# A change to a kernel

A Trainium2 kernel in Tile. Each change is traced through the code before it is run; then its result is given, and at the end why.

## The inputs

From the reference program:

~~~python
D_MODEL = 1024
BATCH = 1
SEQ = 512
DEPTH = 1
EPS = 1e-6
ROPE_THETA = 10000.0
NEG_INF = -1e30
SWA_HEADS = 8
SWA_KV_HEADS = 2
SWA_GROUP = SWA_HEADS // SWA_KV_HEADS
SWA_HEAD_DIM = 64
SWA_WINDOW = 128
SWA_BLOCK = 128
MLA_HEADS = 8
MLA_Q_RANK = 256
MLA_KV_RANK = 128
MLA_NOPE_DIM = 64
MLA_ROPE_DIM = 32
MLA_V_DIM = 64
MLA_QK_DIM = MLA_NOPE_DIM + MLA_ROPE_DIM
MLA_Q_BLOCK = 128
SWA_WIDTH = SWA_HEADS * SWA_HEAD_DIM
MLA_WIDTH = MLA_HEADS * MLA_V_DIM
MIX_WIDTH = SWA_WIDTH + MLA_WIDTH
IN_SIZES = (SWA_HEADS * SWA_HEAD_DIM,
            SWA_KV_HEADS * SWA_HEAD_DIM,
            SWA_KV_HEADS * SWA_HEAD_DIM,
            MLA_Q_RANK,
            MLA_KV_RANK,
            MLA_ROPE_DIM)
IN_WIDTH = int(sum(IN_SIZES))
IN_SPLITS = tuple(int(v) for v in np.cumsum(IN_SIZES)[:-1])
PEER_HEADS = 8
PEER_N_KEYS = 128
PEER_EXPERTS = PEER_N_KEYS * PEER_N_KEYS
PEER_QUERY_DIM = 256
PEER_HALF_DIM = PEER_QUERY_DIM // 2
PEER_TOPK = 16
PEER_TOKEN_BLOCK = 128
def setup_inputs(seed=0):
    out = dict(first_inputs(seed))
    for name, value in second_inputs(seed + 1).items():
        if name != "x":
            out[name + "_2"] = value
    return out
def setup_inputs(seed=0):
    import zlib
    import numpy as np
    out = dict(_drawn_inputs(seed))
    spreads = {}
    factors = {'b_ada': 2.761,
     'swa_sink': 8.0,
     'mla_q_norm': 8.0,
     'mla_kv_norm': 4.559,
     'out_norm_swa': 11.55,
     'out_norm_mla': 4.627,
     'final_norm': 2.718,
     'q_norm_g_2': 8.0,
     'k_norm_g_2': 8.0,
     'pool_b_2': 6.041,
     'pool_scale_2': 10.798,
     'norm2_g_2': 5.328}
    for name, (base, spread) in spreads.items():
        noise = np.random.default_rng([zlib.crc32(name.encode()), seed]).standard_normal(out[name].shape)
        drawn = base * np.exp(spread * noise) if base else spread * noise
        out[name] = __import__('jax').numpy.asarray(drawn.astype(out[name].dtype))
    for name, factor in factors.items():
        out[name] = (out[name] * factor).astype(out[name].dtype)
    return out
~~~

## The kernel

This version passes the check below. Parts that the changes do not touch are left out, as marked.

~~~python
from contextlib import ExitStack
import numpy as np
import concourse.bass as bass
import concourse.tile as tile
from concourse import mybir
from concourse._compat import with_exitstack
FT = mybir.dt.float32
FR = mybir.dt.float32r
F16 = mybir.dt.float16
BF = mybir.dt.bfloat16
I32 = mybir.dt.int32
U32 = mybir.dt.uint32
AF = mybir.ActivationFunctionType
OP = mybir.AluOpType
AX = mybir.AxisListType
PSUM = bass.MemoryType.PSUM
P = 128
S = 512
D = 1024
NB = S // P
KD = D // P
EPS = 1e-6
NEG = -1e30
LOWEST = -3.0e38
FF = 2816
NF = FF // P
THETA = 10000.0
TD = S - P
CH = (44, 42, 42)
RING = 65
GS = 8
GU = 16
GSCALE = 4096.0
WR, WH, SD = 4, 5, 2
RB = 1
ACT_OJ = 3
SH_BUILD, SH_EARLY, SH_MID, SH_LATE = 1.0, 1.0, 3.0, 3.0
V_BADA = 0
V_QN = 48
V_KVN = 50
V_ON = 51
V_N1 = 59
V_QG = 67
V_KG = 68
V_PB = 69
V_PS = 73
V_N2 = 77
V_SINK = 85
NVEC = 93
C_ID, C_RS, C_RM, C_RA, C_BD, C_MASK = 0, 128, 256, 384, 512, 640
NCONST = 640 + 384
class Stream:
    def __init__(self, nc, pool):
        self.nc, self.pool, self.items, self.out, self.raw = nc, pool, [], {}, {}
        self.d = self.s = 0
    def add(self, key, src, dest=None, lo=None):
        self.items.append((key, src, dest, lo))
    def _load(self):
        key, src, _, _ = self.items[self.d]
        n = src.shape[1]
        raw = self.pool.tile([P, 512], FT, name=f"wr{self.d}", tag="wr", bufs=WR)
        self.nc.sync.dma_start(raw[:, :n], src)
        self.raw[self.d] = raw[:, :n]
        self.d += 1
    def _split(self):
# ... lines 66 to 71 left out
        if dest is None:
            hi = self.pool.tile([P, 512], FR, name=f"wh{i}", tag="wh", bufs=WH)[:, :n]
            lo = self.pool.tile([P, 512], FR, name=f"wl{i}", tag="wl", bufs=WH)[:, :n]
        else:
            hi, lo = dest()
        self.nc.scalar.activation(hi, raw, AF.Copy)
        (lo_eng or self.nc.vector).tensor_tensor(lo, raw, hi.bitcast(FT), op=OP.subtract)
        self.out[key] = (hi, lo)
        self.s += 1
    def fill(self):
        while self.d < min(self.s + WR, len(self.items)):
            self._load()
    def upto(self, key, ahead=SD):
        i = next(n for n, it in enumerate(self.items) if it[0] == key)
        while self.s <= min(i + ahead, len(self.items) - 1):
            if self.items[self.s][2] is not None and self.s > i:
                break
            self._split()
        self.fill()
    def get(self, key, ahead=SD):
        self.upto(key, ahead)
        return self.out.pop(key)
@with_exitstack
def body(ctx, tc, a):
    nc = tc.nc
    V, A, G, T = nc.vector, nc.scalar, nc.gpsimd, nc.tensor
    def pool(st, name, bufs=1, side="left", **kw):
        return st.enter_context(tc.tile_pool(name=name, bufs=bufs, side=side, reuse_waits="tile", **kw))
    def psum(st, name, bufs=8):
        return pool(st, name, bufs, space=PSUM)
    keep = pool(ctx, "keep")
    small = pool(ctx, "small", 4)
    wst = pool(ctx, "wst")
    xd = nc.dram_tensor("x_mid", (S, D), FT, kind="Internal").ap()
    vec = keep.tile([P, NVEC], FT, name="vec")
    con = keep.tile([P, NCONST - 384], FT, name="con")
    ident = con[:, C_ID:C_ID + P]
    mod = keep.tile([P, 48], FT, name="mod")
    ones = keep.tile([P, 1], FT, name="ones")
    V.memset(ones, 1.0)
    ws = Stream(nc, wst)
    def rstd(ss, n, inv, nm):
        t = small.tile([P, n], FT, name=f"rs_t{nm}", tag=f"rs_t{n}")
        V.tensor_scalar(t, ss, inv, EPS, op0=OP.mult, op1=OP.add)
        return rsqrt(t, n, nm)
    def rsqrt(t, n, nm):
        r = small.tile([P, n], FT, name=f"rs_r{nm}", tag=f"rs_r{n}")
        u = small.tile([P, n], FT, name=f"rs_u{nm}", tag=f"rs_u{n}")
        V.tensor_scalar(u.bitcast(I32), t.bitcast(I32), 1, None, op0=OP.arith_shift_right)
        V.tensor_scalar(r.bitcast(I32), u.bitcast(I32), -1.0, float(0x5F3759DF), op0=OP.mult, op1=OP.add)
        for _ in range(3):
            V.tensor_mul(u, r, r)
            V.scalar_tensor_tensor(u, u, -0.5, t, op0=OP.mult, op1=OP.mult)
            V.scalar_tensor_tensor(r, u, 1.5, r, op0=OP.add, op1=OP.mult)
        return r
    def mm3(out, lh, ll, rh, rl, start, stop):
        T.matmul(out, lh, rh, start=start, stop=False)
        T.matmul(out, lh, rl, start=False, stop=False)
        T.matmul(out, ll, rh, start=False, stop=stop)
    def lin(pt, w, kt, o, xh, xl):
        for k in range(kt):
            wh, wl = w[k // 4]
            c = slice(k % 4 * P, (k % 4 + 1) * P)
            mm3(pt[:, o], wh[:, c], wl[:, c], xh(k), xl(k), k == 0, k == kt - 1)
    ALL = slice(0, S)
    def mod_row(ps, tag, row, c0, nm):
        for k0 in range(0, KD, 2):
            pt = ps.tile([P, 2 * P], FT, name=f"{nm}{k0}", tag=tag)
            for k in range(k0, k0 + 2):
                T.matmul(pt[:, (k - k0) * P:(k - k0 + 1) * P],
                         mod[:, c0 + k:c0 + k + 1].to_broadcast([P, P]), ident, start=True, stop=True)
            A.activation(row[:, k0 * P:(k0 + 2) * P], pt, AF.Copy)
    def transposed(pl, ps, xn, dst, gain, bias, nm, lo_eng=None, tag="ps"):
        for k0 in range(0, KD, 4):
            pt = ps.tile([P, 4, P], FT, name=f"{nm}pt{k0}", tag=tag)
            for k in range(4):
                T.transpose(pt[:, k], xn[:, (k0 + k) * P:(k0 + k + 1) * P], ident)
            t = pl.tile([P, 4, P], FT, name=f"{nm}t{k0}", tag="nt", bufs=2)
            for k in range(4):
                if bias is None:
                    V.tensor_scalar(t[:, k], pt[:, k], gain(k0 + k), None, op0=OP.mult)
                elif k % 2:
                    A.activation(t[:, k], pt[:, k], AF.Identity, scale=gain(k0 + k), bias=bias(k0 + k))
                else:
                    V.tensor_scalar(t[:, k], pt[:, k], gain(k0 + k), bias(k0 + k), op0=OP.mult, op1=OP.add)
            h, l = dst(k0)
            A.activation(h, t, AF.Copy)
            (lo_eng or V).tensor_tensor(l, t, h.bitcast(FT), op=OP.subtract)
    def attend(pl, ps, qf, kf, vf, pairs, scale, nm, done, mask=None, sink=None):
        units = [(j, b, e) for j in range(len(pairs)) for b in range(NB) for e in range(2)]
        st = {}
        def keys(b):
            return (max(b - 1, 0), min(b + 2, NB)) if mask is not None else (0, NB)
        def scores(u):
            j, b, e = units[u]
            h = pairs[j][e]
            k0, k1 = keys(b)
            n = (k1 - k0) * P
            sc = ps.tile([P, 512], FT, name=f"{nm}sc{u}", tag="sc", bufs=4)
# ... lines 171 to 180 left out
        def soft_max(u):
            s = st[u]
            h = pairs[units[u][0]][units[u][2]]
            mx = small.tile([P, 1], FT, name=f"{nm}mx{u}", tag="mx")
            V.tensor_reduce(mx, s["sc"][:, :s["n"]], axis=AX.X, op=OP.max)
            s["nm"] = small.tile([P, 1], FT, name=f"{nm}nm{u}", tag="nm")
            if sink is None:
                V.tensor_scalar(s["nm"], mx, -scale, None, op0=OP.mult)
            else:
                V.tensor_scalar(mx, mx, scale, sink[:, h:h + 1], op0=OP.mult, op1=OP.max)
                V.tensor_scalar(s["nm"], mx, -1.0, None, op0=OP.mult)
        def soft_exp(u):
            s = st[u]
            h = pairs[units[u][0]][units[u][2]]
            s["p"] = pl.tile([P, 512], FT, name=f"{nm}p{u}", tag="pp", bufs=5)
            s["rs"] = small.tile([P, 2], FT, name=f"{nm}rs{u}", tag="rs", bufs=6)
            A.activation(s["p"][:, :s["n"]], s["sc"][:, :s["n"]], AF.Exp, bias=s["nm"], scale=scale,
                         accum_out=s["rs"][:, 0:1])
            if sink is not None:
                A.activation(s["rs"][:, 1:2], sink[:, h:h + 1], AF.Exp, bias=s["nm"])
        def soft_norm(u):
            s = st[u]
            if sink is not None:
                V.tensor_add(s["rs"][:, 0:1], s["rs"][:, 0:1], s["rs"][:, 1:2])
            V.reciprocal(s["rs"][:, 0:1], s["rs"][:, 0:1])
            G.tensor_scalar(s["p"][:, :s["n"]], s["p"][:, :s["n"]], s["rs"][:, 0:1], None, op0=OP.mult)
        def flip(u):
            s = st[u]
            s["pt"] = ps.tile([P, 512], FT, name=f"{nm}pt{u}", tag="pt", bufs=2)
            for c in range(0, s["n"], P):
                T.transpose(s["pt"][:, c:c + P], s["p"][:, c:c + P], ident)
        def evac(u):
            s = st[u]
            s["pT"] = pl.tile([P, 512], FT, name=f"{nm}pT{u}", tag="pT", bufs=4)
            if u % 3 == 0:
                V.tensor_copy(s["pT"][:, :s["n"]], s["pt"][:, :s["n"]])
            else:
                A.activation(s["pT"][:, :s["n"]], s["pt"][:, :s["n"]], AF.Copy)
        po = {}
        def values(u):
            j, b, _ = units[u]
            if b == 0:
                po[j] = ps.tile([P, S], FT, name=f"{nm}po{j}", tag="po", bufs=2)
            k0, k1 = keys(b)
            for kt in range(k0, k1):
                for e in range(2):
                    T.matmul(po[j][e * 64:(e + 1) * 64, b * P:(b + 1) * P], vf(kt, pairs[j][e]),
                             st[u + e]["pT"][:, (kt - k0) * P:(kt - k0 + 1) * P], start=kt == k0, stop=kt == k1 - 1)
            if b == NB - 1:
                done(j, po.pop(j))
            del st[u], st[u + 1]
        n = len(units)
        for u in range(-3, n + 2):
            if u + 3 < n:
# ... lines 235 to 247 left out
            yield
    def run(*gens):
        for g in gens:
            for _ in g:
                pass
    def rope(pl, ps, raw, rot, cos, sin, nm, rows=slice(0, P), tag="ps"):
        pr = ps.tile([P, S], FT, name=f"{nm}pr", tag=tag)
        T.matmul(pr, con[:, rot:rot + P], raw, start=True, stop=True)
        t = pl.tile([P, S], FT, name=f"{nm}rt", tag="rt", bufs=RB)
        u = pl.tile([P, S], FT, name=f"{nm}ru", tag="ru", bufs=RB)
        G.tensor_tensor(u[rows], raw[rows], cos[rows], op=OP.mult)
        V.tensor_mul(t[rows], pr[rows], sin[rows])
        V.tensor_add(t[rows], t[rows], u[rows])
        return t
# ... lines 262 to 273 left out
    def add_rows(key, src, ks):
        for k in ks:
            for n in range(2):
                cl = slice(n * 512, (n + 1) * 512)
                ws.add((key, k, n), src[k * P:(k + 1) * P, cl],
                       dest=lambda k=k, cl=cl: (wo[key, k][0][:, cl], wo[key, k][1][:, cl]))
    def rows_tiles(pl, key, ks):
        for k in ks:
            wo[key, k] = [pl.tile([P, D], FR, name=f"{key}{k}{c}") for c in "hl"]
    def take_rows(key, k):
        for n in range(2):
            ws.get((key, k, n), 0)
# ... lines 286 to 289 left out
    AHEAD = RING - CH[0]
    def add_u(b):
        for c in range(2):
            ws.add(("u", b, c), a["uT"][b][:, c * 512:(c + 1) * 512])
# ... lines 294 to 313 left out
    x = pool(rx, "x", side="right").tile([P, NB, D], FT, name="x")
    rm = ExitStack()
    mixT = pool(rm, "mixT", side="right").tile([P, 2, KD, S], FR, name="mixT")
# ... lines 317 to 321 left out
    cs = pa.tile([P, D], FT, name="cs")
    nc.scalar.dma_start(cs, a["c"].to_broadcast([P, D]))
    for b in range(NB):
        nc.sync.dma_start(x[:, b], a["x"][b * P:(b + 1) * P, :])
    nc.scalar.dma_start(vec, a["vecs"])
    nc.scalar.dma_start(con, a["consts"][:, :NCONST - 384])
    A.activation(cs, cs, AF.Silu)
    tabs = pq.tile([P, 2, S], FT, name="tabs")
    tabm = pa.tile([P, 3, S], FT, name="tabm")
    maskf = pq.tile([P, 384], FT, name="maskf")
# ... lines 332 to 334 left out
    maskb = pq.tile([P, 384], BF, name="maskb")
    identb = pq.tile([P, P], BF, name="identb")
    qs = pq.tile([P, 2, 4, S], FR, name="qs")
    ks = pq.tile([P, 2, S], FR, name="ks")
    va = pa.tile([P, NB, P], FT, name="va")
    def ada_dma(pl, m, eng, bufs):
        wa = pl.tile([P, D], FT, name=f"wa{m}", tag="wa", bufs=bufs)
        eng.dma_start(wa, a["w_adaT"][m * P:(m + 1) * P, :])
        return wa
    with ExitStack() as s1:
        p1 = pool(s1, "p1")
        pb = pool(s1, "pb", 2)
# ... lines 347 to 349 left out
        qa23["t"] = p0.tile([P, 2, KD, 256], FR, name="qa23")
        xnT = p0.tile([P, KD, S], FT, name="xnT")
        ss = small.tile([P, NB], FT, name="ss1", tag="ss4")
        for b in range(NB):
            sq = p0.tile([P, D], BF, name=f"sq1{b}", tag="xn", bufs=1)
# ... lines 355 to 357 left out
        for b in range(NB):
            xn = p0.tile([P, D], FT, name=f"xn{b}", tag="xn", bufs=1)
            V.tensor_scalar(xn, x[:, b], r1[:, b:b + 1], None, op0=OP.mult)
            for k0 in range(0, KD, 4):
                pt = ps.tile([P, 4, P], FT, name=f"xpt{b}_{k0}", tag="ps")
# ... lines 363 to 366 left out
        acc = [ps.tile([P, 512], FT, name=f"acc1{i}", tag="ps") for i in range(8)]
        for k in range(KD):
# ... lines 369 to 371 left out
            for m in (k, k + 8):
                w = was.pop(m)
                V.scalar_tensor_tensor(w, w, 1.0, cs, op0=OP.mult, op1=OP.mult, accum_out=mod[:, m:m + 1])
            V.tensor_add(mod[:, k:k + 9:8], mod[:, k:k + 9:8], vec[:, V_BADA + k:V_BADA + k + 9:8])
            V.tensor_scalar(mod[:, k + 8:k + 9], mod[:, k + 8:k + 9], 1.0, None, op0=OP.add)
            t = p0.tile([P, S], FT, name=f"h1{k}", tag="ht", bufs=2)
            V.tensor_scalar(t, xnT[:, k], mod[:, k + 8:k + 9], mod[:, k:k + 1], op0=OP.mult, op1=OP.add)
            A.activation(hT[:, k], t, AF.Copy)
            G.tensor_tensor(hl[:, k], t, hT[:, k].bitcast(FT), op=OP.subtract)
            w0 = ws.get(("in", k, 0), 1)
            w1 = ws.get(("in", k, 1), 1)
# ... lines 383 to 391 left out
        def raw_copy(pt, nm):
            raw = pb.tile([P, S], FT, name=nm, tag="raw", bufs=3)
            A.activation(raw, pt, AF.Copy)
            return raw
        def q_split(t, hi, lo, rows=slice(0, P)):
            A.activation(hi, t[rows], AF.Copy)
            G.tensor_tensor(lo, t[rows], hi.bitcast(FT), op=OP.subtract)
        raw_kr = raw_copy(acc[4], "rawkr")
        raw_ka = raw_copy(acc[5], "rawka")
        qa = {}
        for i in (2, 3):
            qa[i] = ps.tile([P, S], FT, name=f"qa{i}", tag="ps")
# ... lines 404 to 406 left out
            if i == 2:
                lss = small.tile([P, 2, NB], FT, name="lss", tag="lss")
                lj = pb.tile([P, 256], BF, name="lj", tag="lj", bufs=1)
# ... lines 410 to 412 left out
                lt = small.tile([P, 2, NB], FT, name="lt", tag="lt")
# ... lines 414 to 416 left out
                lat = p1.tile([P, NB, 384], FT, name="lat")
# ... lines 418 to 421 left out
        lT = p1.tile([P, 2, 3, S], FR, name="lT")
        for f in (2, 0, 1):
            pt = ps.tile([P, S], FT, name=f"lpt{f}", tag="ps")
            for b in range(NB):
                T.transpose(pt[:, b * P:(b + 1) * P], lat[:, b, f * P:(f + 1) * P], ident)
            g = vec[:, V_QN + f:V_QN + f + 1]
            A.activation(lT[:, 0, f], pt, AF.Copy, scale=g)
            V.scalar_tensor_tensor(lT[:, 1, f], pt, g, lT[:, 0, f].bitcast(FT), op0=OP.mult, op1=OP.subtract)
        s0.close()
        qm = pool(rp, "qm", side="right").tile([P, 8, S], FT, name="qm")
        vm = pool(rp, "vm", side="right").tile([P, NB, 512], FT, name="vm")
        pada = pool(rp, "pada", side="right")
        km = pool(rp, "km", side="right").tile([P, 8, S], FT, name="km")
        t = rope(pb, ps, raw_ka, C_RS, tabs[:, 0], tabs[:, 1], "ka")
        q_split(t, ks[:, 0], ks[:, 1])
        raws = {0: raw_copy(acc[6], "rawq0")}
        for i in range(4):
# ... lines 439 to 442 left out
            if i == 0:
                t = rope(pb, ps, raw_kr, C_RM, tabm[:, 1], tabm[:, 2], "kr", rows=slice(64, P))
                for h in range(8):
                    G.tensor_copy(km[64:, h], t[64:])
        for h in range(8):
            if h % 2 == 0:
                w = ws.get(("qup", h // 2))
            pt = ps.tile([P, S], FT, name=f"qu{h}", tag="ps")
# ... lines 451 to 453 left out
        for h in range(8):
            if h % 4 == 0:
                w = ws.get(("kup", h // 4))
            pt = ps.tile([P, S], FT, name=f"kup{h}", tag="ps")
            c = slice(h % 4 * P, (h % 4 + 1) * P)
            mm3(pt, w[0][:, c], w[1][:, c], lT[:, 0, 2], lT[:, 1, 2], True, True)
            A.activation(km[:64, h], pt[:64], AF.Copy)
        w = ws.get(("vup",))
        for b in range(NB):
            pt = ps.tile([P, 512], FT, name=f"vup{b}", tag="ps")
# ... lines 464 to 471 left out
    sums = small.tile([P, 2, NB], FT, name="sums", tag="sums")
    def attn_done(half, pc1):
        sq = pc1.tile([P, 4, S], FT, name=f"osq{half}", tag="osq")
        def done(j, po):
            f = 4 * half + j
            g = vec[:, V_ON + f:V_ON + f + 1]
            A.activation(mixT[:, 0, f], po, AF.Copy, scale=g)
            V.scalar_tensor_tensor(mixT[:, 1, f], po, g, mixT[:, 0, f].bitcast(FT), op0=OP.mult, op1=OP.subtract)
            A.activation(sq[:, j], po, AF.Square)
            if j == 3:
                pt = ps.tile([P, NB], FT, name=f"oss{half}", tag="po", bufs=2)
                for b in range(NB):
                    for i in range(4):
                        T.matmul(pt[:, b:b + 1], sq[:, i, b * P:(b + 1) * P], ones, start=i == 0, stop=i == 3)
                V.tensor_copy(sums[:, half], pt)
        return done
    def ada_rest(pl, ms, nm, bufs=2):
        prev = None
        if bufs == 1:
            for m in ms:
                w = ada_dma(pl, m, nc.gpsimd, 1)
                yield
                G.tensor_tensor(w, w, cs, op=OP.mult)
                yield
                A.activation(w, w, AF.Copy, accum_out=mod[:, m:m + 1])
                yield
            return
        for m in list(ms) + [None]:
            if m is not None:
                w = ada_dma(pl, m, nc.gpsimd, bufs)
                yield
            if prev is not None:
                G.tensor_tensor(prev[1], prev[1], cs, op=OP.mult)
                yield
                A.activation(prev[1], prev[1], AF.Copy, accum_out=mod[:, prev[0]:prev[0] + 1])
            if m is not None:
                prev = (m, w)
            yield
    def zip_run(main, side, every=1):
        n = 0
        for _ in main:
            n += 1
            if n % every == 0:
                next(side, None)
    ada = ada_rest(pada, range(16, 40), "a")
    zip_run(attend(pc, ps, lambda h: (qs[(h // 4) * 64:(h // 4) * 64 + 64, 0, h % 4],
# ... lines 518 to 520 left out
                   [(j, j + 4) for j in range(4)], 64 ** -0.5, "sw", attn_done(0, pc1),
                   mask=(identb, maskb), sink=vec[:, V_SINK:V_SINK + 8]), ada)
    fa.close()
    rq.close()
# ... lines 525 to 529 left out
    def wo_loads():
        for k in range(4):
            for n in range(2):
                for _ in range(3):
                    yield
                ws.get(("wo", k, n), 0)
    wol = wo_loads()
    def both():
        while True:
            next(wol, None)
            next(ada, None)
            yield
    zip_run(attend(pc, ps, lambda h: (qm[:, h], None), lambda h: (km[:, h], None),
                   lambda kt, h: vm[:, kt, h * 64:(h + 1) * 64],
                   [(2 * j, 2 * j + 1) for j in range(4)], 96 ** -0.5, "ml", attn_done(1, pc1)), both())
    run(wol, ada)
    V.tensor_add(mod[:, 16:40], mod[:, 16:40], vec[:, V_BADA + 16:V_BADA + 40])
    V.tensor_scalar(mod[:, 32:40], mod[:, 32:40], 1.0, None, op0=OP.add)
    orr = rstd(sums.rearrange("p a b -> p (a b)"), 8, 1.0 / 512, "orr")
    fa.close()
# ... lines 550 to 555 left out
    ga = pd1.tile([P, D], FT, name="ga")
    mod_row(ps, "ps", ga, 16, "ga")
    rows_tiles(pd1, "wo", range(4, 8))
    for half in range(2):
        for b in range(NB):
# ... lines 561 to 563 left out
            for n in range(2):
                cl = slice(n * 512, (n + 1) * 512)
                pt = ps.tile([P, 512], FT, name=f"wo{half}{b}{n}", tag="ps")
# ... lines 567 to 570 left out
                t = pd.tile([P, 512], FT, name=f"wot{half}{b}{n}", tag="wot")
# ... lines 572 to 582 left out
    hD = pk.tile([P, 2, KD, TD], FR, name="hD")
    hn = pk.tile([P, D], FT, name="hn")
    gw0 = pk.tile([P, P], FT, name="gw0")
    idx = pk.tile([P, P], I32, name="idx")
    iT = pk.tile([P, 2, TD], F16, name="iT")
    iTn = pk.tile([P, TD], FT, name="iTn")
    gp = pk.tile([P, TD, 2], F16, name="gp")
    ioth = pk.tile([P, P], F16, name="ioth")
    s1 = ExitStack()
    p1 = pool(s1, "pe1")
    pb = pool(s1, "pe", 2)
    ps = psum(s1, "pse")
    iotf = p1.tile([P, P], FT, name="iotf")
    G.iota(iotf, pattern=[[1, P]], base=0, channel_multiplier=0, allow_small_or_imprecise_dtypes=True)
    V.tensor_copy(ioth, iotf)
    h0 = p1.tile([P, 2, KD, P], FR, name="h0")
    gw = p1.tile([P, NB, P], FT, name="gw")
    ix = p1.tile([P, 2, NB, P], FT, name="ix")
    with ExitStack() as s2:
        pn = pool(s2, "pn", 2)
        for b in range(NB):
            sq = pn.tile([P, D], BF, name=f"sq2{b}", tag="sq", bufs=1)
            ss = small.tile([P, 1], FT, name=f"ss2{b}", tag="nss")
            A.activation(sq, x[:, b], AF.Square, accum_out=ss)
            r = rstd(ss, 1, 1.0 / D, f"n2{b}")
            xn = pn.tile([P, D], FT, name=f"xn2{b}", tag="xn")
            V.tensor_scalar(xn, x[:, b], r, None, op0=OP.mult)
            def dst(k0, b=b):
                if b == 0:
                    return h0[:, 0, k0:k0 + 4], h0[:, 1, k0:k0 + 4]
                c = slice((b - 1) * P, b * P)
                return hD[:, 0, k0:k0 + 4, c], hD[:, 1, k0:k0 + 4, c]
            transposed(pn, ps, xn, dst, lambda k: mod[:, 32 + k:33 + k], lambda k: mod[:, 24 + k:25 + k], f"n2{b}", G)
        ws.upto(("qy", 0, 1), 0)
        for k0 in range(0, KD, 4):
            pt = ps.tile([P, 4, P], FT, name=f"hn{k0}", tag="ps")
            t = pn.tile([P, 4, P], FT, name=f"hs{k0}", tag="hs")
# ... lines 620 to 625 left out
    ring = pool(rg, "ring", side="right").tile([P, RING, TD], FT, name="ring")
    qps = {}
    def query(m):
        w = [ws.get(("qy", m, c)) for c in range(2)]
        qps[m] = ps.tile([P, S], FT, name=f"qp{m}", tag="ps")
        lin(qps[m], w, KD, slice(0, P), lambda k: h0[:, 0, k], lambda k: h0[:, 1, k])
        lin(qps[m], w, KD, slice(P, S), lambda k: hD[:, 0, k], lambda k: hD[:, 1, k])
    def level1(m, top, tif):
        q = m % 2
        qy = pb.tile([P, S], FT, name=f"qy{m}", tag="qy")
        A.activation(qy, qps.pop(m), AF.Copy)
        if m + 1 < 16:
            query(m + 1)
        sk = pb.tile([P, P], FT, name=f"sk{m}", tag="sk")
        nc.scalar.dma_start(sk, a["subT"][:, m * P:(m + 1) * P])
        p2 = ps.tile([P, NB, P], FT, name=f"sco{m}", tag="ps")
        for b in range(NB):
            T.matmul(p2[:, b], qy[:, b * P:(b + 1) * P], sk, start=True, stop=True)
        sc = pb.tile([P, NB, P], FT, name=f"scs{m}", tag="scs", bufs=2)
        A.activation(sc, p2, AF.Copy)
        ti = pb.tile([P, NB, 16], U32, name=f"tpi{m}", tag="tpi")
        for b in range(NB):
            V.max(out=top[:, b, q, 0:8], in_=sc[:, b])
            V.max_index(out=ti[:, b, 0:8], in_max=top[:, b, q, 0:8], in_values=sc[:, b])
            V.match_replace(out=sc[:, b], in_to_replace=top[:, b, q, 0:8], in_values=sc[:, b], imm_value=LOWEST)
            V.max(out=top[:, b, q, 8:16], in_=sc[:, b])
            V.max_index(out=ti[:, b, 8:16], in_max=top[:, b, q, 8:16], in_values=sc[:, b])
        V.tensor_copy(tif[:, :, q], ti)
    def level2(h, top, tif):
        cand = pb.tile([P, NB, 80], FT, name=f"cand{h}", tag="cand")
        V.tensor_tensor(cand[:, :, 0:16], top[:, :, 0, 0:1].to_broadcast([P, NB, 16]), top[:, :, 1, :], op=OP.add)
        V.tensor_tensor(cand[:, :, 16:72].rearrange("p b (u w) -> p b u w", w=8),
                        top[:, :, 0, 1:8, None].to_broadcast([P, NB, 7, 8]),
                        top[:, :, 1, None, 0:8].to_broadcast([P, NB, 7, 8]), op=OP.add)
        V.tensor_tensor(cand[:, :, 72:80], top[:, :, 0, 8:16], top[:, :, 1, 0:1].to_broadcast([P, NB, 8]), op=OP.add)
        best = pb.tile([P, NB, 16], FT, name=f"best{h}", tag="best")
        pos = pb.tile([P, NB, 16], U32, name=f"pos{h}", tag="pos")
        for b in range(NB):
            V.max(out=best[:, b, 0:8], in_=cand[:, b])
            V.max_index(out=pos[:, b, 0:8], in_max=best[:, b, 0:8], in_values=cand[:, b])
            V.match_replace(out=cand[:, b], in_to_replace=best[:, b, 0:8], in_values=cand[:, b], imm_value=LOWEST)
            V.max(out=best[:, b, 8:16], in_=cand[:, b])
            V.max_index(out=pos[:, b, 8:16], in_max=best[:, b, 8:16], in_values=cand[:, b])
        sh = [P, NB, 16]
        pf = pb.tile(sh, FT, name=f"pf{h}", tag="pf")
        V.tensor_copy(pf, pos)
        t1 = pb.tile(sh, FT, name=f"t1{h}", tag="t1")
        V.tensor_scalar(t1, pf, 8.0, 0.0, op0=OP.subtract, op1=OP.max)
        ti = pb.tile(sh, I32, name=f"ti{h}", tag="ti")
        V.tensor_copy(ti, t1)
        V.tensor_scalar(ti, ti, 3, None, op0=OP.arith_shift_right)
        a1 = pb.tile(sh, FT, name=f"a1{h}", tag="a1")
        V.tensor_copy(a1, ti)
        V.tensor_scalar(t1, pf, 16.0, -8.0, op0=OP.is_ge, op1=OP.mult)
        V.tensor_add(t1, t1, pf)
        V.scalar_tensor_tensor(t1, a1, -8.0, t1, op0=OP.mult, op1=OP.add)
        V.tensor_scalar(pf, pf, 72.0, 0.0, op0=OP.subtract, op1=OP.max)
        V.tensor_add(a1, a1, pf)
        V.tensor_sub(t1, t1, pf)
        hs = slice(h * 16, (h + 1) * 16)
        ge = pb.tile(sh, FT, name=f"ge{h}", tag="ge")
        V.tensor_tensor(ge, best, best[:, :, 0:1].to_broadcast(sh), op=OP.subtract)
        A.activation(ge, ge, AF.Exp)
        for q, w in ((0, a1), (1, t1)):
            for k0, n in ((0, 8), (8, 16)):
                eq = pb.tile([P, NB, 8, n], FT, name=f"eq{h}_{q}_{k0}", tag="eq", bufs=3)
                V.tensor_tensor(eq, w[:, :, k0:k0 + 8, None].to_broadcast([P, NB, 8, n]),
                                iotf[:, None, None, 0:n].to_broadcast([P, NB, 8, n]), op=OP.is_equal)
                G.tensor_tensor(eq, eq, tif[:, :, q, None, 0:n].to_broadcast([P, NB, 8, n]), op=OP.mult)
                flush(2)
                eqs.append((ix[:, q, :, h * 16 + k0:h * 16 + k0 + 8], eq))
        gs = pb.tile([P, NB], FT, name=f"gs{h}", tag="gs")
        V.tensor_reduce(gs, ge, axis=AX.X, op=OP.add)
        V.reciprocal(gs, gs)
        V.tensor_tensor(gw[:, :, hs], ge, gs[:, :, None].to_broadcast(sh), op=OP.mult)
    eqs = []
    def flush(n=0):
        while len(eqs) > n:
            o, e = eqs.pop(0)
            V.tensor_reduce(o, e, axis=AX.X, op=OP.add)
    query(0)
    ada = ada_rest(pb, range(40, 48), "b", 1)
    for h in range(8):
        top = pb.tile([P, NB, 2, 16], FT, name=f"top{h}", tag="top")
        tif = pb.tile([P, NB, 2, 16], FT, name=f"tif{h}", tag="tif")
        level1(2 * h, top, tif)
        flush()
        level1(2 * h + 1, top, tif)
        level2(h, top, tif)
        for _ in range(3):
            next(ada, None)
    flush()
    run(ada)
    V.tensor_add(mod[:, 40:48], mod[:, 40:48], vec[:, V_BADA + 40:V_BADA + 48])
    V.scalar_tensor_tensor(idx, ix[:, 0, 0], 128.0, ix[:, 1, 0], op0=OP.mult, op1=OP.add)
    V.tensor_copy(gw0, gw[:, 0])
    for q in (1, 0, 2):
        pt = ps.tile([P, 512], FT, name=f"ixT{q}", tag="ps")
# ... lines 724 to 729 left out
        else:
            gt = pb.tile([P, TD], FT, name="gt", tag="qy")
            A.activation(gt, pt[:, :TD], AF.Copy, scale=GSCALE)
            V.tensor_copy(gp[:, :, 1], gt)
            V.tensor_tensor(gp[:, :, 0], gt, gp[:, :, 1], op=OP.subtract)
    s1.close()
    gp32 = gp.rearrange("p t c -> p (t c)").bitcast(FT)
# ... lines 737 to 741 left out
    act = pac.tile([P, P], FT, name="act")
    acc = pac.tile([P, D], FT, name="acc")
    vac = [ps.tile([P, 512], FT, name=f"vac{i}") for i in range(6)]
    starts = [sum(CH[:c]) for c in range(3)]
    def gate_hot(c, g, on_act):
        n, i0 = CH[c], starts[c]
        tt = slice(g * GS, (g + 1) * GS)
        oj = pg.tile([P, GS, P], F16, name=f"oj{c}_{g}", tag="oj", bufs=3)
# ... lines 750 to 756 left out
        oi = pg.tile([P, GS, 44], F16, name=f"oi{c}_{g}", tag="oi", bufs=1)
        V.tensor_tensor(oi[:, :, :n], iT[:, 0, tt, None].to_broadcast([P, GS, n]),
                        ioth[:, None, i0:i0 + n].to_broadcast([P, GS, n]), op=OP.is_equal)
        og = pg.tile([P, GS, 44], FT, name=f"og{c}_{g}", tag="og", bufs=3)
        V.tensor_tensor(og[:, :, :n], oi[:, :, :n], gp32[:, tt, None].to_broadcast([P, GS, n]), op=OP.mult)
        return c, g, oj, og
    def gate_sum(c, g, oj, og):
        n, i0 = CH[c], starts[c]
        tt = slice(g * GS, (g + 1) * GS)
        pt = ps.tile([P, GS, 44], FT, name=f"pG{c}_{g}", tag="pG")
# ... lines 767 to 776 left out
    def gate_group(c, g, on_act, lag=2):
        hot.append(gate_hot(c, g, on_act))
        if len(hot) > lag:
            gate_sum(*hot.pop(0))
    gact = {}
    def u_side(b):
        w = [ws.get(("u", b, c)) for c in range(2)]
        pa_ = ps.tile([P, TD], FT, name=f"pA{b}", tag="pA")
        lin(pa_, w, KD, slice(0, TD), lambda k: hD[:, 0, k], lambda k: hD[:, 1, k])
        gact[b] = ring[:, CH[0] + b] if b < AHEAD else pg.tile([P, TD], FT, name=f"ga{b}", tag="ga")
        A.activation(gact[b], pa_, AF.Gelu)
    def weigh(b):
        w = pg.tile([P, TD], FT, name=f"w{b}", tag="w", bufs=1)
        V.tensor_mul(w, gact.pop(b), ring[:, b % RING])
        wh = pg.tile([P, TD], FR, name=f"wwh{b}", tag="wwh")
        A.activation(wh, w, AF.Copy)
        wl = pg.tile([P, TD], FR, name=f"wwl{b}", tag="wwl")
        V.tensor_tensor(wl, w, wh.bitcast(FT), op=OP.subtract)
        return wh, wl
    def v_side(b, wh, wl):
        v = [ws.get(("v", b, n)) for n in range(2)]
        for t in range(3):
            sl = slice(t * P, (t + 1) * P)
            for n in range(2):
                mm3(vac[2 * t + n], wh[:, sl], wl[:, sl], v[n][0], v[n][1], b == 0, b == P - 1)
    units = []
    for j0 in range(0, P, GU):
        for i in range(GU):
            units.append(("u", j0 + i))
            if j0:
                units.append(("v", j0 - GU + i))
    units += [("v", j) for j in range(P - GU, P)]
    def gather(kind, j):
        r = pr.tile([P, D], FT, name=f"{kind}r{j}", tag="row")
        G.indirect_dma_start(out=r, out_offset=None, in_=a[kind],
                             in_offset=bass.IndirectOffsetOnAxis(ap=idx[:, j:j + 1], axis=0))
        if kind == "u":
            V.scalar_tensor_tensor(r, r, 1.0, hn, op0=OP.mult, op1=OP.mult, accum_out=act[:, j:j + 1])
            if j % GU == GU - 1:
                js = slice(j - GU + 1, j + 1)
                A.activation(act[:, js], act[:, js], AF.Gelu)
                V.tensor_mul(act[:, js], act[:, js], gw0[:, js])
        elif j == 0:
            V.tensor_scalar(acc, r, act[:, 0:1], None, op0=OP.mult)
        else:
            V.scalar_tensor_tensor(acc, r, act[:, j:j + 1], acc, op0=OP.mult, op1=OP.add)
    NG = TD // GS
# ... lines 824 to 833 left out
    share = [SH_BUILD if b in build else (SH_EARLY if b < AHEAD else (SH_MID if b < 64 else SH_LATE)) for b in range(P)]
    scale = len(units) / sum(share)
    due, done = 0.0, 0
    wts = weigh(0)
    for b in range(P):
# ... lines 839 to 851 left out
        while done < min(len(units), round(due)):
            gather(*units[done])
            done += 1
    while done < len(units):
        gather(*units[done])
        done += 1
    rg.close()
    rx = ExitStack()
    x = pool(rx, "x2", side="right").tile([P, NB, D], FT, name="x2")
    rm = ExitStack()
    mixT = pool(rm, "mixT2", side="right").tile([P, 2, KD, S], FR, name="mixT2")
# ... lines 863 to 865 left out
    gf = pf.tile([P, D], FT, name="gf")
# ... lines 867 to 869 left out
    fg = pf.tile([P, D], FT, name="fg")
    nc.scalar.dma_start(fg, a["final_norm"].to_broadcast([P, D]))
    for b in range(NB):
# ... lines 873 to 875 left out
        else:
            for n in range(2):
                cl = slice(n * 512, (n + 1) * 512)
                t = pf.tile([P, 512], FT, name=f"pt{b}_{n}", tag="pt", bufs=2)
                V.scalar_tensor_tensor(t, vac[2 * (b - 1) + n], 1.0 / GSCALE, gf[:, cl], op0=OP.mult, op1=OP.mult)
                V.tensor_add(x[:, b, cl], x[:, b, cl], t)
        ss = small.tile([P, 2], FT, name=f"fss{b}", tag="fss")
        sq = pf.tile([P, D], BF, name=f"fsq{b}", tag="fsq")
# ... lines 884 to 887 left out
        s2 = small.tile([P, 2], FT, name=f"fs2{b}", tag="fs2")
# ... lines 889 to 891 left out
        xn = pf.tile([P, D], FT, name=f"xn3{b}", tag="xn", bufs=2)
        V.tensor_scalar(xn, x[:, b], s2[:, 1:2], None, op0=OP.mult)
        G.tensor_scalar(x[:, b], x[:, b], r, None, op0=OP.mult)
        bl = slice(b * P, (b + 1) * P)
        transposed(pf, ps, xn, lambda k0: (hT[:, k0:k0 + 4, bl], hl[:, k0:k0 + 4, bl]),
                   lambda k: vec[:, V_N1 + k:V_N1 + k + 1], None, f"n3{b}", G, tag="pA" if b % 2 else "pG")
    sp.close()
    s1.close()
# ... lines 900 to 902 left out
    tabs = pa.tile([P, 6, S], FT, name="tabs2")
    nc.scalar.dma_start(tabs, a["tabs"].rearrange("n p s -> p n s")[:, 5:11])
    pw = pa.tile([P, 4, P], FT, name="pw")
    nc.scalar.dma_start(pw, a["pool_w"].rearrange("g c d -> c g d"))
    qs = pa.tile([P, 2, 4, S], FR, name="qs2")
    ks = pa.tile([P, 2, S], FR, name="ks2")
    vn = pa.tile([P, NB, P], FT, name="vn2")
    mix2 = pa.tile([P, 2, KD, S], FR, name="mix2")
    with ExitStack() as s1:
        pb = pool(s1, "qb", 2)
        ps = psum(s1, "psq")
        def proj(ms):
            w = {m: [ws.get(("w2", m, c), 1 if len(ms) > 1 else SD) for c in range(2)] for m in ms}
            pt = {m: ps.tile([P, S], FT, name=f"w2p{m}", tag="ps") for m in ms}
            for o in ((slice(0, 256), slice(256, S)) if len(ms) > 1 else (ALL,)):
                for m in ms:
                    lin(pt[m], w[m], KD, o, lambda k: hT[:, k, o], lambda k: hl[:, k, o])
            return pt
        def qk_a(pt, gain, nm):
            raw = pb.tile([P, S], FT, name=f"{nm}raw", tag="qraw", bufs=3)
            V.tensor_copy(raw, pt)
            sq = pb.tile([P, S], FT, name=f"{nm}sq", tag="qsq")
            A.activation(sq, pt, AF.Square)
            return raw, sq
        def qk_b(raw, sq, gain, nm):
            pn = ps.tile([P, NB, 2], FT, name=f"{nm}pn", tag="ps")
            for b in range(NB):
                T.matmul(pn[:, b], sq[:, b * P:(b + 1) * P], con[:, C_BD:C_BD + P:64], start=True, stop=True)
            ss = small.tile([P, NB, 2], FT, name=f"{nm}ss", tag="qss")
            V.tensor_copy(ss, pn)
            return rstd(ss.rearrange("p b h -> p (b h)"), 8, 1.0 / 64, nm)
        def qk_c(raw, r, gain, nm):
            pb2 = ps.tile([P, NB, P], FT, name=f"{nm}pb", tag="ps")
            for b in range(NB):
                for j in range(2):
                    T.matmul(pb2[j * 64:(j + 1) * 64, b],
                             r[:, 2 * b + j:2 * b + j + 1].to_broadcast([P, 64]), ident, start=True, stop=True)
            V.scalar_tensor_tensor(raw, raw, gain, pb2.rearrange("p b t -> p (b t)"), op0=OP.mult, op1=OP.mult)
        def qk_d(raw, hi, lo, nm):
            t = rope(pb, ps, raw, C_RA, tabs[:, 0], tabs[:, 1], nm)
            A.activation(hi, t, AF.Copy)
            G.tensor_tensor(lo, t, hi.bitcast(FT), op=OP.subtract)
        def pool_a(g, pt):
            w = (2, 4, 8, 16)[g]
            pad = pb.tile([P, S + 16], FT, name=f"pad{g}", tag="pad")
# ... lines 948 to 951 left out
            while step < w:
                nx = pb.tile([P, S + 16], FT, name=f"win{g}_{step}", tag="win")
                V.tensor_tensor(nx[:, :n - step], cur[:, :n - step], cur[:, step:n], op=OP.add)
                cur, n, step = nx, n - step, step * 2
            av = pb.tile([P, S], FT, name=f"av{g}", tag="av")
# ... lines 957 to 959 left out
        def pool_b(g, av):
            py = ps.tile([P, S], FT, name=f"py{g}", tag="ps")
            T.matmul(py, pw[:, g], av, start=True, stop=True)
            V.tensor_scalar(av, py, vec[:, V_PB + g:V_PB + g + 1], vec[:, V_PS + g:V_PS + g + 1],
                            op0=OP.add, op1=OP.mult)
            A.activation(mix2[:, 0, 4 + g], av, AF.Copy)
            G.tensor_tensor(mix2[:, 1, 4 + g], av, mix2[:, 0, 4 + g].bitcast(FT), op=OP.subtract)
        kg, qg = vec[:, V_KG:V_KG + 1], vec[:, V_QG:V_QG + 1]
        todo = []
        def chain(pt, gain, hi, lo, nm):
            raw, sq = qk_a(pt, gain, nm)
            yield
            r = qk_b(raw, sq, gain, nm)
            yield
            qk_c(raw, r, gain, nm)
            yield
            qk_d(raw, hi, lo, nm)
        def vchain(pt):
            vt = pb.tile([P, S], FT, name="vt2", tag="vt", bufs=1)
            A.activation(vt, pt, AF.Copy)
            yield
            pv = ps.tile([P, 512], FT, name="pv2", tag="ps")
            for b in range(NB):
                T.transpose(pv[:, b * P:(b + 1) * P], vt[:, b * P:(b + 1) * P], ident)
            A.activation(vn, pv, AF.Copy)
        def pchain(g, pt):
            av = pool_a(g, pt)
            yield
            pool_b(g, av)
        def step():
            for g in list(todo):
                if next(g, 1) == 1:
                    todo.remove(g)
        pt = proj((4, 5))
# ... lines 994 to 1008 left out
    def done2(j, po):
        A.activation(mix2[:, 0, j], po, AF.Copy)
        V.tensor_tensor(mix2[:, 1, j], po, mix2[:, 0, j].bitcast(FT), op=OP.subtract)
    def w4_loads():
        for k in (4, 5, 6, 7):
            for n in range(2):
                for _ in range(3):
                    yield
                ws.get(("w4", k, n), 0)
    side = w4_loads()
    zip_run(attend(pc, ps, lambda h: (qs[(h // 4) * 64:(h // 4) * 64 + 64, 0, h % 4],
# ... lines 1020 to 1022 left out
                   [(j, j + 4) for j in range(4)], 64 ** -0.5, "at", done2), side)
    run(side)
    rm.close()
    s1 = ExitStack()
# ... lines 1027 to 1029 left out
    for half in (1, 0):
        if half == 0:
            pass
        for b in range(NB):
# ... lines 1034 to 1036 left out
            for n in range(2):
                cl = slice(n * 512, (n + 1) * 512)
                pt = ps.tile([P, 512], FT, name=f"w4{half}{b}{n}", tag="sc", bufs=4)
# ... lines 1040 to 1049 left out
    pb = pool(s1, "ra", 2)
    hq = p1.tile([P, 2, KD, S], FR, name="hq")
    hT, hl = hq[:, 0], hq[:, 1]
    fh = p1.tile([P, 2, NF, S], FR, name="fh")
    with ExitStack() as s2:
        ps = psum(s2, "psu")
        for b in range(NB):
            sq = pb.tile([P, D], BF, name=f"sq4{b}", tag="sq", bufs=1)
            ss = small.tile([P, 1], FT, name=f"ss4{b}", tag="nss")
            A.activation(sq, x[:, b], AF.Square, accum_out=ss)
            r = rstd(ss, 1, 1.0 / D, f"n4{b}")
            xn = pb.tile([P, D], FT, name=f"xn4{b}", tag="xn")
            V.tensor_scalar(xn, x[:, b], r, None, op0=OP.mult)
            bl = slice(b * P, (b + 1) * P)
            transposed(pb, ps, xn, lambda k0: (hT[:, k0:k0 + 4, bl], hl[:, k0:k0 + 4, bl]),
                       lambda k: vec[:, V_N2 + k:V_N2 + k + 1], None, f"n4{b}", G)
        def ffn_act(m, pg_, pu):
            sg = pb.tile([P, S], FT, name=f"sg{m}", tag="sg")
            A.activation(sg, pg_, AF.Silu)
            V.tensor_mul(sg, sg, pu)
            A.activation(fh[:, 0, m], sg, AF.Copy)
            V.tensor_tensor(fh[:, 1, m], sg, fh[:, 0, m].bitcast(FT), op=OP.subtract)
        prev = None
        for m in range(NF):
            keys = ("gate", "up")
            if m == 0:
                w = {c: [ws.get((c, m, i), 0) for i in range(2)] for c in keys}
                pt = {c: ps.tile([P, S], FT, name=f"{c}p{m}", tag="ps") for c in keys}
# ... lines 1078 to 1080 left out
            else:
                pt = {}
                for c in keys:
                    w = [ws.get((c, m, i)) for i in range(2)]
                    pt[c] = ps.tile([P, S], FT, name=f"{c}p{m}", tag="ps")
# ... lines 1086 to 1091 left out
    for n in range(2):
        cl = slice(n * 512, (n + 1) * 512)
        pd = [ps.tile([P, 512], FT, name=f"pd{n}_{b}", tag=f"pd{b}") for b in range(NB)]
        for k in range(NF):
            wh, wl = ws.get(("down", n, k))
            for b in range(NB):
                sl = slice(b * P, (b + 1) * P)
                mm3(pd[b], fh[:, 0, k, sl], fh[:, 1, k, sl], wh, wl, k == 0, k == NF - 1)
        for b in range(NB):
            V.tensor_add(x[:, b, cl], x[:, b, cl], pd[b])
# ... lines 1102 to 1104 left out
def _constants():
# ... lines 1106 to 1121 left out
    def table(dim):
        inv = (f(1.0) / (f(THETA) ** (np.arange(0, dim, 2, dtype=f) / f(dim)))).astype(f)
        ang = np.arange(S, dtype=f)[:, None] * inv[None, :]
        return np.cos(ang).T.astype(f), np.sin(ang).T.astype(f)
    tab = np.zeros((11, P, S), f)
    c, s = table(64)
    tab[0] = np.tile(c, (4, 1))
    tab[1] = np.tile(s, (4, 1))
    c, s = table(32)
    tab[2, :64] = 1.0
    tab[2, 64:96] = np.tile(c, (2, 1))
    tab[2, 96:112] = -s
    tab[2, 112:] = s
    tab[3, 64:] = np.tile(c, (4, 1))
    tab[4, 64:] = np.tile(s, (4, 1))
# ... lines 1137 to 1148 left out
def _pack(w):
    k, m = w.shape
    return np.ascontiguousarray(w.reshape(k // P, P, m // P, P).transpose(2, 1, 0, 3)).reshape(m // P, P, k)
def _rows(w):
    return np.ascontiguousarray(w.transpose(1, 0, 2)).reshape(P, -1)
def _cols(v):
    return np.ascontiguousarray(v.reshape(-1, P).T)
def _layout(inp):
# ... lines 1157 to 1172 left out
    vecs = np.concatenate([
        _cols(i["b_ada"][0]), _cols(i["mla_q_norm"][0]), _cols(i["mla_kv_norm"][0]),
        _cols(i["out_norm_swa"][0][order]), _cols(i["out_norm_mla"][0]), _cols(i["norm1_g_2"][0]),
        np.tile(i["q_norm_g_2"][0], 2)[:, None], np.tile(i["k_norm_g_2"][0], 2)[:, None],
# ... lines 1177 to 1190 left out
def kernel(**inputs):
# ... lines 1192 to 1195 left out
    for name, v in _layout(inputs).items():
        v = np.ascontiguousarray(v)
        arrays[f"in_{name}_dram"] = v
        args[name] = nc.dram_tensor(f"in_{name}_dram", v.shape, mybir.dt.from_np(v.dtype), kind="ExternalInput").ap()
    args["out"] = nc.dram_tensor("out_0_dram", (S, D), FT, kind="ExternalOutput").ap()
# ... lines 1201 to 1205 left out
~~~

## The check

Each version is built for the chip and then run in the instruction-level simulator with its race detector on. The run must end, and the outputs must be finite and agree with the reference within bounds. A version can fail by a data race, a semaphore race, a deadlock, NaN or inf, wrong values, a read of memory that it has not written, or a refusal by the build. The simulator fills memory that was never written with NaN and refuses most reads of bytes that still belong to an earlier tile. Tile gives a tile its slot at its first write; tiles of one tag take their slots in the order in which the code first writes them, while other ready work may be reordered; a deadlock over slots is found when the kernel is built.

## Change 1, to the kernel above

~~~diff
--- before.py
+++ after.py
@@ -99,6 +99,7 @@
         return st.enter_context(tc.tile_pool(name=name, bufs=bufs, side=side, reuse_waits="tile", **kw))
     def psum(st, name, bufs=8):
         return pool(st, name, bufs, space=PSUM)
+    ctx.enter_context(tc.manual_schedule())
     keep = pool(ctx, "keep")
     small = pool(ctx, "small", 4)
     wst = pool(ctx, "wst")
@@ -513,7 +514,7 @@
             n += 1
             if n % every == 0:
                 next(side, None)
-    ada = ada_rest(pada, range(16, 40), "a")
+    ada = ada_rest(pada, range(16, 48), "a")
     zip_run(attend(pc, ps, lambda h: (qs[(h // 4) * 64:(h // 4) * 64 + 64, 0, h % 4],
                                       qs[(h // 4) * 64:(h // 4) * 64 + 64, 1, h % 4]),
                    lambda h: (ks[(h // 4) * 64:(h // 4) * 64 + 64, 0], ks[(h // 4) * 64:(h // 4) * 64 + 64, 1]),
@@ -543,7 +544,7 @@
                    lambda kt, h: vm[:, kt, h * 64:(h + 1) * 64],
                    [(2 * j, 2 * j + 1) for j in range(4)], 96 ** -0.5, "ml", attn_done(1, pc1)), both())
     run(wol, ada)
-    V.tensor_add(mod[:, 16:40], mod[:, 16:40], vec[:, V_BADA + 16:V_BADA + 40])
+    V.tensor_add(mod[:, 16:48], mod[:, 16:48], vec[:, V_BADA + 16:V_BADA + 48])
     V.tensor_scalar(mod[:, 32:40], mod[:, 32:40], 1.0, None, op0=OP.add)
     orr = rstd(sums.rearrange("p a b -> p (a b)"), 8, 1.0 / 512, "orr")
     fa.close()
@@ -704,7 +705,6 @@
             o, e = eqs.pop(0)
             V.tensor_reduce(o, e, axis=AX.X, op=OP.add)
     query(0)
-    ada = ada_rest(pb, range(40, 48), "b", 1)
     for h in range(8):
         top = pb.tile([P, NB, 2, 16], FT, name=f"top{h}", tag="top")
         tif = pb.tile([P, NB, 2, 16], FT, name=f"tif{h}", tag="tif")
@@ -712,11 +712,7 @@
         flush()
         level1(2 * h + 1, top, tif)
         level2(h, top, tif)
-        for _ in range(3):
-            next(ada, None)
     flush()
-    run(ada)
-    V.tensor_add(mod[:, 40:48], mod[:, 40:48], vec[:, V_BADA + 40:V_BADA + 48])
     V.scalar_tensor_tensor(idx, ix[:, 0, 0], 128.0, ix[:, 1, 0], op0=OP.mult, op1=OP.add)
     V.tensor_copy(gw0, gw[:, 0])
     for q in (1, 0, 2):
~~~

### Trace

1. The diff, hunk by hunk.
 - Hunk 1: enters `tc.manual_schedule()` on `ctx`, before `keep`, `small` and `wst` exist, so it covers the whole body. It names no buffer.
 - Hunk 2: `ada_rest(pada, range(16, 48), "a")` makes 32 trips instead of 24, on tag "wa" of `pada` (2 slots), `cs` and `mod` columns 16..47.
 - Hunk 3: the bias add widens to `mod[:, 16:48]` and `vec[:, 16:48]`.
 - Hunks 4 and 5: remove the second `ada_rest` (pool `pb`, 1 slot), its `next` and `run` calls, and the add on columns 40..47.

2. Names and indices. `mod` has 48 columns, so 16:48 stays inside. `vec[:, V_BADA + 16:V_BADA + 48]` ends at `V_QN = 48`, so it takes only b_ada. `w_adaT` rows `47*128..48*128` were already read by the removed generator. The add of 1.0 still covers 32:40 only. Columns 40..47 get the same sum and the same bias, only earlier.

3. Does the longer generator run to its end? `attend` yields once per trip of `range(-3, n + 2)`. With n = 4*4*2 = 32 that is 37 trips, or 74 over both attentions. Thirty-two rows at 3 yields each come to about 96. `run(wol, ada)` drains the rest before the widened add, so every column is written before its read.

4. Slots of "wa" in written order. Trip m=16 loads slot 0. Trip 17 loads slot 1, then multiplies and sums row 16. Trip 18 loads into slot 0, whose readers are already written above it. The last trip (None) handles row 47. A strict order suits this loop. `cs` was read by the removed code in an even later phase, so its bytes outlive this use.

5. Removed block. Its DMA, multiply and activation on `pb` go, along with the waits on that single "wa" slot. Nothing printed afterwards reads that tile, and `ada` is not used after the loop. The pool only shrinks.

6. Now hunk 1. What does a manual schedule change? The name takes ordering away from the scheduler and leaves it as written, so the code must hold with each engine following its written order. Previously ready work could move ahead of an instruction that was waiting for a slot. The question is whether any tag depends on that freedom.

7. Weight stream, "wr" with 4 slots: `fill` loads only while `d < s + WR`, so load d reuses the tile of split d-4, already written. "wh" with 5: `query(m)` takes items 2m and 2m+1 and splits up to 2m+3, four tiles live. `proj((4, 5))` takes four items at ahead 1, five at most. `ffn` at m=0 takes four at ahead 0. These fit in written order.

8. Tag "eq" in `level2`, `bufs=3`. The loop body writes `V.tensor_tensor(eq, ...)`, then `G.tensor_tensor(eq, eq, ...)`, then `flush(2)`, then `eqs.append(...)`. Per head there are 2*2 = 4 trips. By hand for h=0, list empty:
 - trip 0: writes e0; flush does nothing; list [e0].
 - trip 1: writes e1; list [e0, e1].
 - trip 2: writes e2; length 2 is not above 2, so no reduce; list [e0, e1, e2].
 - trip 3: the first write of e3 needs a slot. All three belong to e0, e1 and e2, none of which has been reduced.
 The reduce of e0 is `V.tensor_reduce(o, e, ...)` in the `flush(2)` that stands after e3's write, on the same Vector engine.

9. Can an earlier flush rescue it? `flush()` with n=0 stands between the two `level1` calls, before `level2`; it empties the list only before trip 0. No flush stands between trips 2 and 3 except trip 2's own, which finds length 2. In written order e3 waits for e0's release, and e0's release waits for a reduce queued behind e3. With reordering the reduce was ready and could pass the stalled write; that is how the loop closed before.

10. Other tags with hidden lines: the order inside `attend`'s main loop and some readers of `acc` lie in left-out lines, so they are not judged.

11. Weighing. Hunks 2 to 5 keep values and slots sound. Hunk 1 turns the "eq" loop into a cycle at the first head, independent of data. It is a slot wait, so the build would meet it before any simulated value. The remaining doubt is whether the manual schedule really holds each engine to written order. The forecast is a deadlock over the "eq" slots.

Verdict before the run: it deadlocks (chance of passing: 15 in 100).

### Result

The version deadlocked.

~~~text
DeadlockException: Deadlock detected!
Tile wr59_3684 (needed by I-3685, InstDMACopy from kernel.py::62) is waiting for a slot of tag 'wr' of pool 'wst' (bufs=4); all of that tag's slots are held by wr55_3433, wr56_3439, wr57_3527, wr58_3533.
Tile eq0_1_8_3668 (needed by I-3669, InstTensorTensor from kernel.py::693) is waiting for a slot of tag 'eq' of pool 'pe' (bufs=3); all of that tag's slots are held by eq0_0_0_3659, eq0_0_8_3662, eq0_1_0_3665.
If the tiles on a line above must be live at the same time, raise bufs= for their tag or give some of them another tag.
  line 1197, in kernel: with tile.TileContext(nc) as tc:
~~~

## Trying a fix

Steps 8 and 9 found this: eq0_1_8 is e3, and the three holders are e0 to e2. Held in order by `tc.manual_schedule()`, wr59 likely waits behind it, for wr55's split. To keep three slots, the repair can place e0's reduce before e3's first write, as moving `flush(2)` does.

~~~diff
--- before.py
+++ after.py
@@ -690,9 +690,9 @@
         for q, w in ((0, a1), (1, t1)):
             for k0, n in ((0, 8), (8, 16)):
+                flush(2)
                 eq = pb.tile([P, NB, 8, n], FT, name=f"eq{h}_{q}_{k0}", tag="eq", bufs=3)
                 V.tensor_tensor(eq, w[:, :, k0:k0 + 8, None].to_broadcast([P, NB, 8, n]),
                                 iotf[:, None, None, 0:n].to_broadcast([P, NB, 8, n]), op=OP.is_equal)
                 G.tensor_tensor(eq, eq, tif[:, :, q, None, 0:n].to_broadcast([P, NB, 8, n]), op=OP.mult)
-                flush(2)
                 eqs.append((ix[:, q, :, h * 16 + k0:h * 16 + k0 + 8], eq))
         gs = pb.tile([P, NB], FT, name=f"gs{h}", tag="gs")
~~~

At trip 3 the list holds three tiles, so `flush(2)` writes the reduce of e0 before e3's first write. Each head's "eq" loop starts with an empty list, so three slots suffice, and values and space stay the same. The wr wait should clear once the Vector queue moves. A later tag, such as "ga" or "row", may hide the same slip in left-out lines; the printed `gate_group` order fits its three slots. Chance of passing: 82 in 100.

The patched version passed the check.

The run confirms the moved `flush(2)`, with every hunk of the change kept, and that no later tag deadlocks in written order, "ga" and "row" included. The patch cures the fault and gives up nothing: with three slots, e3's write could never precede e0's reduce. That the wr59 wait hung on the eq stall is borne out by its disappearance. The patched version was not run on a chip.

## Why change 1 failed

The rule is that in a kept written order, the last use of the tile whose slot is to be taken must not stand behind the write that takes it, in the same engine's queue or through a chain of waits. Here both are Vector instructions, so the reduce has to be written first. It follows from in-order engines and from slots given at the first write. Before the change the scheduler could take the reduce, ready and independent, ahead of the stalled write; `tc.manual_schedule()` took that freedom away, and the loop itself was not touched.

On a chip. The build stops while the instructions are being ordered, so no program exists and nothing reaches a chip.

The trace in hindsight. The forecast was right. Steps 8 and 9 decided it and hold. The counts of step 7 hold too: `query(m)` recounts to four live tiles and `proj((4, 5))` to five. The "32 trips" of step 1 counts rows; the closing None makes a 33rd trip, which changes nothing. Step 6 inferred from the name what a manual schedule does; both runs fit that inference. Step 7 did not foresee wr59 waiting: its count of slots is sound, but a weight load also waits when the GpSimd work of an earlier split is stuck in the queue. The passing run of the patched version, with the manual schedule kept, shows that the written order was at fault only at the "eq" loop.

To carry over. When a change makes Tile keep the written order, run each rotating tag by hand and check that the last use of the oldest tile does not wait, in its engine's queue or through other waits, behind the write that needs its slot; a deferred `flush` after the write, on the same engine, is one too late.
